# A change to a kernel

A Trainium2 kernel in raw Bass. Each change is traced through the code before it is run; then its result is given, and at the end why.

## The inputs

From the reference program:

~~~python
D_MODEL = 1024
BATCH = 1
SEQ = 256
DEPTH = 1
D_MIX = D_MODEL
ATTN_HEADS = 8
HEAD_DIM = 64
D_ATTN = ATTN_HEADS * HEAD_DIM
CONV_GROUPS = 8
D_CONV = D_MIX - D_ATTN
CONV_WIDTH = 3
IDX_HEADS = 8
IDX_DIM = 64
MAX_TOPK = 256
Q_BLOCK = 128
PEER_HEADS = 8
PEER_KEYS = 128
PEER_EXPERTS = PEER_KEYS * PEER_KEYS
PEER_HALF = 128
PEER_QDIM = 2 * PEER_HALF
PEER_TOPK = 16
EPS = 1e-6
SPLITS = [D_ATTN, D_ATTN, D_ATTN, D_CONV, D_CONV, D_CONV, IDX_HEADS * IDX_DIM, IDX_DIM, IDX_HEADS]
D_IN = sum(SPLITS)
GRID_W = 64
CTX_LEN = 256
RET_HEADS = 4
RET_DK = 256
RET_DV = 512
RET_CHUNK = 128
FOURIER_GROUPS = 4
FOURIER_DG = 256
D_FF = 2816
ROPE_BASE = 10000.0
N_MOD = 9
RET_QK = RET_HEADS * RET_DK
RET_V = RET_HEADS * RET_DV
FOURIER_W = FOURIER_GROUPS * FOURIER_DG
IN_COLS = 2 * RET_QK + 2 * RET_V + FOURIER_W + 2 * D_MODEL
_drawn_inputs = setup_inputs
def setup_inputs(seed=0):
    out = dict(first_inputs(seed))
    for name, value in second_inputs(seed + 1).items():
        if name != "x":
            out[name + "_2"] = value
    return out
def setup_inputs(seed=0):
    import zlib
    import numpy as np
    out = dict(_drawn_inputs(seed))
    spreads = {}
    factors = {'norm2_w': 3.5,
     'q_norm_w': 8.0,
     'k_norm_w': 8.0,
     'conv_b': 8.0,
     'attn_out_norm_w': 3.962,
     'conv_out_norm_w': 4.451,
     'c_ctx_2': 5.199,
     'b_ada_2': 3.814,
     'norm_ffn1_2': 8.0,
     'norm_mix_2': 8.0,
     'decay_bwd_2': 21.36,
     'ret_gn_w_2': 26.01,
     'norm_ffn2_2': 30.93,
     'norm_final_2': 7.905}
    for name, (base, spread) in spreads.items():
        noise = np.random.default_rng([zlib.crc32(name.encode()), seed]).standard_normal(out[name].shape)
        drawn = base * np.exp(spread * noise) if base else spread * noise
        out[name] = __import__('jax').numpy.asarray(drawn.astype(out[name].dtype))
    for name, factor in factors.items():
        out[name] = (out[name] * factor).astype(out[name].dtype)
    return out
~~~

## The kernel

This version passes the check below. Parts that the changes do not touch are left out, as marked.

~~~python
from contextlib import ExitStack
import numpy as np
import concourse.bass as bass
from concourse import mybir
ALU = mybir.AluOpType
ACT = mybir.ActivationFunctionType
F32 = mybir.dt.float32
F32R = mybir.dt.float32r
U32 = mybir.dt.uint32
AX_X = mybir.AxisListType.X
P = 128
D = 1024
KD = D // P
L = 256
NT = L // P
EPS = 1e-6
BANKS = 8
BANK = 512
HEADS, HD = 8, 64
ATT = HEADS * HD
KA = ATT // P
TOPK = L // 4
PH, PK, PSEL = 8, 128, 16
# ... lines 24 to 64 left out
def shape_constants():
# ... lines 66 to 79 left out
    row, col = (tok // 64).astype(np.float32), (tok % 64).astype(np.float32)
# ... lines 81 to 83 left out
    late = np.concatenate([decay, dft, rope, xi], 1)
# ... lines 85 to 120 left out
def program(nc, dram, out):
# ... lines 122 to 129 left out
    with ExitStack() as ctx:
        def sb(name, width, dt=F32):
            return ctx.enter_context(nc.sbuf_tensor(name, [P, width], dt))
# ... lines 133 to 136 left out
        def sem(name):
            if name not in sems:
                sems[name] = ctx.enter_context(nc.semaphore(name))
            return sems[name]
        psum = ctx.enter_context(nc.psum_tensor("psum", [P, BANKS, BANK], F32))
        ring, ring_r = twin("ring", RING * SLAB)
        x_t = sb("x_t", KD * L)[:].rearrange("p (k t) -> p k t", k=KD)
        h_words, h_words_r = twin("h_t", KD * L)
        h_t, h_lo = (t[:].rearrange("p (k t) -> p k t", k=KD) for t in (h_words, h_words_r))
        prm = sb("prm", PARAM_W)
        early = sb("early", EARLY_W)
        ones = sb("ones", P)
# ... lines 149 to 153 left out
        rstd = sb("rstd", L)
# ... lines 155 to 162 left out
        def param(name):
            at, w = PARAM_AT[name]
            return prm[:, at:at + w]
# ... lines 166 to 168 left out
        ident = const("ident")
        silu_v = silu[:, 0:24].rearrange("p (k s) -> p k s", s=3)
        scale_of = {}
# ... lines 172 to 197 left out
        sq1 = arena[:, G0 + 13064:G0 + 15112].rearrange("p (k t) -> p k t", k=KD)
# ... lines 199 to 229 left out
        stat = small[:, 2568:2584]
# ... lines 231 to 240 left out
        sq2 = small[:, 0:2048].rearrange("p (k t) -> p k t", k=KD)
# ... lines 242 to 281 left out
        group_done = sem("group_done")
        drained = {"act": sem("act_drained"), "dve": sem("dve_drained")}
# ... lines 284 to 286 left out
        groups, index, bank_of, done_at = [], {}, {}, {}
        cycle, at_bank, tenant = list(range(BANKS)), [0], {}
# ... lines 289 to 295 left out
        def emptied(name):
            _, who, count = groups[index[name]]
            return drained[who], count
        block = ctx.enter_context(nc.Block())
        @block.tensor
        def _(pe):
            def begin(name, who):
                bank = cycle[at_bank[0] % len(cycle)]
                at_bank[0] += 1
                if bank in tenant:
                    pe.wait_ge(*tenant[bank])
                count = 1 + sum(g[1] == who for g in groups)
                index[name] = len(groups)
                bank_of[name] = bank
                groups.append((name, who, count))
                tenant[bank] = (drained[who], count)
                return psum[:, bank, :]
            def end(ins):
                ins.then_inc(group_done, 1)
# ... lines 315 to 323 left out
            def release():
                slab_free[used[0] - 1] = (group_done, len(groups))
                while used[0] in early_used:
                    used[0] += 1
            def late_mod_row(m):
                n = late_mods[m]
                pe.wait_ge(landed[slots[n][0]], 16 * slots[n][1])
                row_of(m, ring[:, slots[n][0] * SLAB:(slots[n][0] + 1) * SLAB])
                slab_free[n] = (group_done, len(groups))
                early_used.add(n)
            def gap_mod_row(m):
                j, use = (m - GAP) % 4, (m - GAP) // 4
                pe.wait_ge(gap_landed[j], 16 * (use + 1))
# ... lines 337 to 342 stand in the diff
                for k in range(kb):
                    last = mm(o[:, 0:L], ones[:], sq[:, k, :], k == 0, k == kb - 1)
                end(last)
            turned = [0]
            def mod_turn(m):
                pe.wait_ge(*emptied(f"row{m}"))
                o = begin(f"mod{m}", "act")
                a, w = (0, 1) if MODS[m][0] == "w_ada" else (1, 2)
                for j in range(4):
                    last = mm(o[:, j * w:(j + 1) * w], mod_row_at(m)[:, j * P:(j + 1) * P], const("pick3")[:, a:a + w], True, True)
                end(last)
                turned[0] += 1
# ... lines 355 to 357 left out
            def row_of(m, slab):
                w = slab.rearrange("p (k n) -> p k n", k=KD)
                o = begin(f"row{m}", "act")
                for k in range(KD):
                    g = 32 * (k % 4)
                    last = mm(o[g:g + 32, 0:BANK], silu[:, 3 * k:3 * k + 32], w[:, k, :], k < 4, k >= 4)
# ... lines 364 to 376 left out
            def piece_end(ins, name=None):
                if name:
                    end(ins)
                    piece_of[name] = len(piece_read)
                    piece_read.append((group_done, len(groups)))
                else:
                    mid[0] += 1
                    ins.then_inc(piece_done, 1)
                    piece_read.append((piece_done, mid[0]))
                n = pieces[len(piece_read) - 1][0]
                if len(piece_read) == len(pieces) or pieces[len(piece_read)][0] != n:
                    assert used[0] == n
                    used[0] += 1
                    release()
            def three(o, w_hi, w_lo, a_hi, a_lo, first, last):
# ... lines 392 to 398 stand in the diff
                    for j in range(2):
                        for part in range(kb // KD):
                            (k0, k1, _, _), w_hi, w_lo = next_piece()
                            for k in range(k0, k1):
                                if k in need:
                                    pe.wait_ge(*need.pop(k))
                                last = three(o[:, j * L:(j + 1) * L], w_hi[:, k - k0, :], w_lo[:, k - k0, :],
# ... lines 406 to 411 stand in the diff
                    for part in range(4):
                        (k0, k1, _, _), w_hi, w_lo = next_piece()
                        for t in range(NT):
                            ts = slice(t * P, (t + 1) * P)
                            for k in range(k0, k1):
                                mm(o[t], h_hi[:, k, ts], w_hi[:, k - k0, :], k == 0, False)
                                mm(o[t], h_lo[:, k, ts], w_hi[:, k - k0, :], False, False)
                                last = mm(o[t], h_hi[:, k, ts], w_lo[:, k - k0, :], False, k == KD - 1)
                            if part == 3 and t < NT - 1:
                                end(last)
                        piece_end(last, f"{tag}{NT * i + NT - 1}" if part == 3 else None)
                    piece_of[f"{tag}{NT * i}"] = piece_of[f"{tag}{NT * i + 1}"]
            def norm_need(m):
# ... lines 425 to 431 stand in the diff
                        name = f"{tag}_{'ab'[half]}{i}"
                        o = begin(name, who)
                        for j in range(2):
                            _, w_hi, w_lo = next_piece()
                            for k in range(KD):
                                if k in need:
                                    pe.wait_ge(*need.pop(k))
                                last = three(o[:, j * L:(j + 1) * L], w_hi[:, k, :], w_lo[:, k, :], h_hi[:, k, :],
                                             h_lo[:, k, :], k == 0, k == KD - 1)
                            piece_end(last, name if j else None)
                    for m in turns[2 * i:2 * i + 2]:
                        mod_turn(m)
                for i in range(8):
                    o = begin(f"{tag}_y{i}", "dve")
                    for part in range(3):
                        (k0, k1, _, _), w_hi, w_lo = next_piece()
                        if i == 0:
                            pe.wait_ge(sem("hid_split"), 11 * f + k1 // 2)
                        for k in range(k0, k1):
# ... lines 451 to 469 stand in the diff
            w = next_slab("w_idx", 0).rearrange("p (k n) -> p k n", k=KD)
            o = begin("ik", "act")
            for k in range(KD):
                last = mm(o[:, 0:L], w[:, k, 0:P], h_t[:, k, :], k == 0, k == KD - 1)
            end(last)
            o = begin("iw", "act")
            for t in range(NT):
                for k in range(KD):
                    last = mm(o[:, t * 8:t * 8 + 8], h_t[:, k, t * P:(t + 1) * P], w[:, k, P:P + 8], k == 0, k == KD - 1)
            end(last)
            release()
            pe.wait_ge(*emptied("ik"))
            for t in range(NT):
                for h in range(8):
                    r = 64 * (h % 2)
                    n = (t + 1) * P
                    o = begin(f"is{t}_{h}", "act")
                    end(mm(o[:, 0:n], iq_t[r:r + 64, h // 2, t * P:(t + 1) * P], ik_t[r:r + 64, 0:n], True, True))
            split_feature("q", 2, h1_hi, h_lo_1, "act")
            split_feature("k", 2, h1_hi, h_lo_1, "act")
# ... lines 490 to 513 left out
            for t in range(NT):
                pe.wait_ge(sem("probs"), t + 1)
                for i in range(2 * (t + 1)):
                    o = begin(f"pt{t}_{i}", "act")
                    for j in range(4):
                        h, s = divmod(4 * i + j, t + 1)
                        last = nc.tensor.transpose(o[:, j * P:(j + 1) * P], probs[t][:, h, s * P:(s + 1) * P], ident)
                    end(last)
# ... lines 522 to 524 left out
            for j in range(KA):
                o = begin(f"pv{j}", "act")
                for h in (2 * j, 2 * j + 1):
                    c = (h % 2) * L
                    last = mm(o[:, c:c + P], v_n[:, 0, j * P:(j + 1) * P], p_t0[:, h, :], True, True)
                    for s in range(2):
                        last = mm(o[:, c + P:c + L], v_n[:, s, j * P:(j + 1) * P], p_t1[:, h, s, :], s == 0, s == 1)
                end(last)
            mod_steps(8, 10)
# ... lines 534 to 541 stand in the diff
                split_feature("pq", 2, lambda k: h_hi_2[:, k, :], h_lo_2, "act", need=need, start=2 * i)
                need = None
                if i == 0:
                    pe.wait_ge(sem("subkeys"), 16)
                pe.wait_ge(*emptied(f"pq{2 * i + 1}"))
                for t in range(NT):
                    o = begin(f"ks{t}_{i}", "act")
                    for j in range(4):
                        hp = 4 * i + j
                        last = mm(o[:, j * P:(j + 1) * P], pq_t[:, hp, t * P:(t + 1) * P], subkeys[:, hp, :], True, True)
                    end(last)
            pe.wait_ge(sem("h_n2"), 1)
            for t in range(NT):
                for i in range(2):
                    o = begin(f"ht{t}_{i}", "act")
                    for j in range(4):
                        last = nc.tensor.transpose(o[:, j * P:(j + 1) * P], h_t[:, 4 * i + j, t * P:(t + 1) * P], ident)
                    end(last)
# ... lines 560 to 644 left out
            for n in range(BATCHES):
# ... lines 646 to 650 left out
                if b == 0:
                    for bank in sum_banks[t]:
                        pe.wait_ge(*tenant[bank])
                pe.wait_ge(sem("diag"), n + 1)
                for half, bank in enumerate(sum_banks[t]):
                    last = mm(psum[:, bank, :], diag[:, n % (GBUF // 2), :],
                              rows[BATCH * n % GBUF][:, D + half * BANK:D + (half + 1) * BANK], b == 0, b == PER_TILE - 1)
                last.then_inc(sem("row_free_pe"), 1)
                if b == PER_TILE - 1:
                    for bank in sum_banks[t]:
                        tenant[bank] = (sem("experts"), t + 1)
            assert next(ctx_chunks, "none") == "none" and taken_chunks == CTX_CHUNKS
            cycle[:] = range(BANKS)
            gap_mod_row(22)
# ... lines 665 to 677 stand in the diff
            split_feature("f", 4, h_hi_of, h_lo, "act")
            pe.wait_ge(*emptied("f3"))
            pe.wait_ge(sem("dft"), 16)
            for t in range(NT):
                for g in range(FG):
                    o = begin(f"z{t}_{g}", "act")
                    for k in range(2):
                        last = mm(o[:, 0:BANK], f_t[:, 2 * g + k, t * P:(t + 1) * P],
                                  dft[:, k, :, :].rearrange("p a c -> p (a c)"), k == 0, k == 1)
                    end(last)
            pe.wait_ge(*emptied("z1_3"))
            for i in range(4):
                o = begin(f"mx{i}", "dve")
                for j in range(2):
                    n = 0
                    for t in range(NT):
                        for a in range(2):
                            last = mm(o[:, j * L:(j + 1) * L], dft_z[:, t, i, a, j * P:(j + 1) * P], dft[:, t, a, :],
# ... lines 696 to 698 left out
            split_feature("pf", 4, lambda k: mixed_hi[:, k, :], mixed_lo, "dve",
                          need={k: emptied(f"mx{k // 2}") for k in range(0, KD, 2)})
# ... lines 701 to 705 left out
            def scores(h):
                for name, keys in (("sc", rk_t), ("cs", kc_t)):
# ... lines 708 to 712 left out
                    end(last)
            scores(0)
            for h in range(RH):
                for t in range(NT):
                    o = begin(f"o{h}_{t}", "dve")
                    for name, weights_, values in (("sc", sc_t, rv), ("cs", cs_t, vc)):
                        pe.wait_ge(*emptied(f"{name}{h}"))
                        for s in range(NT):
                            last = mm(o[:, 0:DV], weights_[h % 2][:, s, t * P:(t + 1) * P], values[:, s, h * DV:(h + 1) * DV],
                                      name == "sc" and s == 0, name == "cs" and s == 1)
                    end(last)
                if h + 1 < RH:
                    scores(h + 1)
                for t in range(NT):
                    pe.wait_ge(*emptied(f"o{h}_{t}"))
                    o = begin(f"ot{h}_{t}", "dve")
                    for j in range(4):
                        last = nc.tensor.transpose(o[:, j * P:(j + 1) * P], o_n[t][:, j * P:(j + 1) * P], ident)
                    end(last)
# ... lines 732 to 742 stand in the diff
            sp.dma_start(prm[:], dram["params"]).then_inc(sem("params"), 16)
            for n, (name, i, words) in enumerate(slabs):
                slot, _, replaced = slots[n]
                if slabs[n][:2] == ("peer_wq", 1):
                    sp.wait_ge(sem("y_mix"), 2 * KA)
# ... lines 748 to 755 left out
                if n == 1:
                    sp.dma_start(x_t.rearrange("p k t -> p (k t)"), dram["x"]).then_inc(sem("x_landed"), 16)
                    sp.dma_start(early[:], dram["early"]).then_inc(sem("early_landed"), 16)
                if n == second_at + SPLIT_RING - 1:
# ... lines 760 to 764 left out
                    for dst, at, w in ((late_decay, 0, LATE_DECAY), (rope, LATE_DECAY + LATE_DFT, LATE_ROPE),
                                       (late_xi, LATE_DECAY + LATE_DFT + LATE_ROPE, LATE_XI)):
                        s = "p m t i -> p (m t i)" if w == LATE_DECAY else "p a t -> p (a t)"
                        sp.dma_start(dst.rearrange(s), dram["late"][:, at:at + w]).then_inc(sem("late"), 16)
                    for j in range(2):
                        sp.wait_ge(group_done, index[f"row{GAP + j}"] + 1)
                        sp.dma_start(gap_slab[j], dram["w_ada_2"][MODS[GAP + 4 + j][1]]).then_inc(gap_landed[j], 16)
                    sp.wait_ge(group_done, index["row27"] + 1)
                    sp.dma_start(dft.rearrange("p k a c -> p (k a c)"),
                                 dram["late"][:, LATE_DECAY:LATE_DECAY + LATE_DFT]).then_inc(sem("dft"), 16)
            sp.wait_ge(sem("out_ready"), 1)
            sp.dma_start(out, h_t.rearrange("p k t -> p (k t)")).then_inc(sem("stored"), 16)
# ... lines 777 to 806 left out
        @block.scalar
        def _(act):
            taken, roots = [0], [0]
            def root(ap):
# ... lines 811 to 816 stand in the diff
                    i = hi_count[0]
                    hi_count[0] += 1
                    if i >= PIECES:
                        act.wait_ge(*piece_read[i - PIECES])
# ... lines 821 to 828 left out
            def take(name):
                _, who, count = groups[index[name]]
                if name in piece_of:
                    ahead(name)
                taken[0] += 1
                assert who == "act" and count == taken[0], (name, who, count, taken[0])
                act.wait_ge(group_done, index[name] + 1)
                return psum[:, bank_of[name], :]
            def drain(ins):
                ins.then_inc(drained["act"], 1)
            def flat(ap):
                return ap.rearrange("p a t -> p (a t)")
            def copy_out(name, dst, func=ACT.Copy, width=BANK, scale=1.0):
                drain(nc.scalar.activation(dst, take(name)[:, 0:width], func, scale=scale))
            def square(tag, dst, src, kb):
                nc.scalar.activation(flat(dst[:, 0:kb, :]), flat(src), ACT.Square).then_inc(sem("sq_" + tag), 1)
            def normed_hi(m, shift, hi):
                for k in range(KD):
                    act.wait_ge(sem("h_scaled"), KD * m + k + 1)
# ... lines 848 to 850 left out
            def mod_row_of(m):
                if 2 <= m < GAP:
                    act.wait_ge(group_done, index[f"mod{m - 2}"] + 1)
# ... lines 854 to 868 left out
            def norm_hi(tag, m, shift, names, sq=sq2, hi=h_hi, then=(), row=None):
                for k in range(KD):
                    if names:
                        name = names[k * len(names) // KD]
                        ahead(name)
                        act.wait_ge(*emptied(name))
# ... lines 875 to 883 stand in the diff
                h, a = divmod(n, 2)
                if n >= 2:
                    act.wait_ge(sem("decay_used"), n - 1)
                nc.scalar.activation(decay_tmp[:, a], late_decay[:, a].rearrange("p t i -> p (t i)"), ACT.Exp,
                                     scale=lg[:, 4 * a + h:4 * a + h + 1]).then_inc(sem("decay_exp"), 1)
            def xi_of(h):
# ... lines 890 to 893 left out
                for a in range(2):
                    last = nc.scalar.activation(xi[:, h % 2, a, :], late_xi[:, a, :], ACT.Exp,
                                                scale=lg[:, 4 * a + h:4 * a + h + 1])
                last.then_inc(sem("xi"), 1)
            def split_ff_act(tag, f, turns):
                for i in range(12):
                    if i < 11:
                        for m in turns[2 * i - 2:2 * i] if i else ():
                            mod_turned(m)
                        drain(nc.scalar.activation(flat(hid[:, 2 * i:2 * i + 2, :]), take(f"{tag}_a{i}"), ACT.Silu))
# ... lines 904 to 910 left out
                        act.wait_ge(*emptied(f"{tag}_b{i - 1}"))
                        nc.scalar.activation(flat(hid_hi[:, 2 * i - 2:2 * i, :]), flat(hid[:, 2 * i - 2:2 * i, :]),
                                             ACT.Copy).then_inc(sem("hid_hi"), 1)
            act.wait_ge(sem("params"), 16)
# ... lines 915 to 927 stand in the diff
            copy_out("ik", ik_t, width=L)
            copy_out("iw", iw.rearrange("p t h -> p (t h)"), width=16)
            for t in range(NT):
# ... lines 931 to 935 left out
            for a, tag in ((0, "q"), (1, "k")):
                for i in range(2):
                    o = take(f"{tag}{i}")
                    nc.scalar.activation(flat(raw[:, a, 2 * i:2 * i + 2, :]), o, ACT.Copy)
                    drain(nc.scalar.activation(flat(raw_sq[:, a, 2 * i:2 * i + 2, :]), o, ACT.Square))
            for i in range(2):
                copy_out(f"cc{i}", flat(gate_c[:, 2 * i:2 * i + 2, :]))
            for a in range(2):
                for i in range(2):
                    root(flat(raw_sq[:, a, 2 * i:2 * i + 2, :]))
# ... lines 946 to 950 left out
            for t in range(NT):
                act.wait_ge(sem("shifted"), t + 1)
                nc.scalar.activation(probs[t], probs[t], ACT.Exp, scale=ATT_SCALE).then_inc(sem("exped"), 1)
# ... lines 954 to 962 left out
            for j in range(KA):
                o = take(f"pv{j}")
                nc.scalar.activation(y_att[0:64, j, :], o[0:64, 0:L], ACT.Copy)
                drain(nc.scalar.activation(y_att[64:128, j, :], o[64:128, L:2 * L], ACT.Copy))
            mod_steps(8, 10)
            act.wait_ge(sem("y_mix"), KA)
            act.wait_ge(drained["act"], taken[0])
            square("att", sq1, y_att, KA)
            nc.scalar.activation(flat(h_hi_1[:, KA:KD, :]), flat(y_mix[:, KA:KD, :]), ACT.Copy).then_inc(sem("y_hi"), 1)
            root(rstd[:])
            for j in range(KA):
                act.wait_ge(sem("y_mix"), KA + j + 1)
# ... lines 975 to 988 left out
            def context():
# ... lines 990 to 994 left out
                for i in range(11):
# ... lines 996 to 998 left out
                    drain(nc.scalar.activation(flat(hid_c[:, 2 * i:2 * i + 2, :]), take(f"fc_a{i}"), ACT.Silu))
# ... lines 1000 to 1015 left out
            def gate_and_diagonal(n):
# ... lines 1017 to 1019 left out
                for s in (1, 0):
                    nc.scalar.activation(weights[:, n % 8, s:s + 1], gate[:, BATCH * n + s:BATCH * n + s + 1], ACT.Identity,
                                         scale=acts[:, n % 8, s:s + 1]).then_inc(sem("weights"), 1)
                act.wait_ge(sem("weights"), BATCH * (n + 1))
                act.wait_ge(sem("row_free_pe"), n + 1)
                nc.scalar.activation(diag[:, n % (GBUF // 2), :], ident, ACT.Identity,
                                     scale=weights[:, n % 8, 0:1]).then_inc(sem("diag"), 1)
            act.wait_ge(sem("lg"), 1)
            for a in range(2):
                for t in range(NT):
                    at = EARLY_AT["age"][0] + 2 * a + t
                    for h in range(RH):
                        c = (a * NT + t) * RH + h
                        last = nc.scalar.activation(fade[:, c:c + 1], early[:, at:at + 1], ACT.Exp,
                                                    scale=lg[:, 4 * a + h:4 * a + h + 1])
# ... lines 1035 to 1057 left out
            act.wait_ge(sem("late"), 48)
# ... lines 1059 to 1066 left out
            for t in range(NT):
                for g in range(FG):
                    o = take(f"z{t}_{g}")
                    nc.scalar.activation(dft_z[:, t, g, 0, :], o[:, 0:256], ACT.Copy)
                    drain(nc.scalar.activation(dft_z[:, t, g, 1, :], o[:, 256:512], ACT.Copy, scale=-1.0))
            for i in range(4):
                act.wait_ge(group_done, index[f"mx{i}"] + 1)
# ... lines 1074 to 1084 left out
            for h in range(RH):
                for t in range(NT):
                    root(stat[:, 8:9])
# ... lines 1088 to 1095 left out
                                     ACT.Copy).then_inc(sem("m_hi"), 1)
            norm_hi("x3", 4, mod2_v[:, 6, :, 0], [f"w2o{i}" for i in range(4)], row=29)
            split_ff_act("f2", 1, (29,))
            norm_hi("fin", None, None, [f"f2_y{i}" for i in range(8)])
# ... lines 1100 to 1106 stand in the diff
                steps[s.name] = steps.get(s.name, 0) + 1
                v.wait_ge(s, steps[s.name])
            lo_count = [first_pieces]
            def split_until(q):
# ... lines 1111 to 1119 left out
            def take(name):
                _, who, count = groups[index[name]]
                if name in piece_of:
                    ahead(name)
                taken[0] += 1
                assert who == "dve" and count == taken[0], (name, who, count, taken[0])
                v.wait_ge(group_done, index[name] + 1)
                return psum[:, bank_of[name], :]
            def drain(ins):
                step(ins, drained["dve"])
            def flat(ap):
                return ap.rearrange("p a t -> p (a t)")
            TT, TS, STT = nc.vector.tensor_tensor, nc.vector.tensor_scalar, nc.vector.scalar_tensor_tensor
# ... lines 1133 to 1142 stand in the diff
                step(TT(dst, src, rstd[:].unsqueeze(1).to_broadcast([P, KD, L]), ALU.mult))
                for k in range(KD):
                    last = TS(dst[:, k, :], dst[:, k, :], scale_of[tag][:, k:k + 1], shift[:, k:k + 1], ALU.mult, ALU.add)
                    if k < KD - 1:
                        last.then_inc(chain, 1)
                        steps[chain.name] += 1
                step(last, sem("h_" + tag))
            def rest(dst, src, hi, s):
# ... lines 1151 to 1164 stand in the diff
                        v.wait_ge(sem("h_hi"), KD * m + b + 1)
                        STT(lo[:, b, :], h_t[:, b, :], shift[:, b:b + 1], hi[:, b, :].bitcast(F32), ALU.add,
                            ALU.subtract).then_inc(sem("h_split"), 1)
                if lo is not h_lo:
                    v.wait_ge(sem("h_split"), KD * (m + 1))
                    for k in range(KD):
                        TS(h_t[:, k, :], h_t[:, k, :], shift[:, k:k + 1], None, ALU.add).then_inc(sem("h_whole"), 1)
                    v.wait_ge(sem("h_whole"), KD * (m + 1))
                    step(nc.vector.memset(stat[:, 0:1], 0.0), sem("h_" + tag))
            def decay(n):
# ... lines 1175 to 1180 left out
                else:
                    step(TT(decay_tmp[:, 1], decay_tmp[:, 1], mask, ALU.mult))
                    step(TT(flat(decay_t[:, h]), flat(decay_t[:, h]), decay_tmp[:, 1], ALU.add), sem("decay_used"))
            def fade_scores(h):
                v.wait_ge(sem("fade"), 1)
                v.wait_ge(sem("xi"), h + 1)
                for t in range(NT):
                    c = [(a * NT + t) * RH + h for a in range(2)]
                    step(TS(ctx_decay[:, h, t, :], xi[:, h % 2, 0, :], fade[:, c[0]:c[0] + 1], None, ALU.mult))
                    step(STT(ctx_decay[:, h, t, :], xi[:, h % 2, 1, :], fade[:, c[1]:c[1] + 1], ctx_decay[:, h, t, :],
                             ALU.mult, ALU.add), sem("ctx_decay") if t == NT - 1 else chain)
# ... lines 1192 to 1195 left out
            def split_ff_dve(tag, f, gate):
                for i in range(12):
# ... lines 1198 to 1202 left out
                    if i < 11:
# ... lines 1204 to 1206 left out
                        drain(TT(hb, hb, o, ALU.mult))
# ... lines 1208 to 1215 left out
                for i in range(8):
                    drain(STT(x_t[:, i, :], take(f"{tag}_y{i}")[:, 0:L], gate[:, i:i + 1], x_t[:, i, :],
# ... lines 1218 to 1222 left out
            def residual(names, dst, gate, per):
                n = 0
                for name in names:
                    o = take(name)
                    for j in range(per):
                        ins = STT(dst[:, n, :], o[:, j * L:(j + 1) * L], gate[:, n:n + 1], dst[:, n, :], ALU.mult, ALU.add)
# ... lines 1229 to 1231 left out
                    drain(ins)
            nc.vector.memset(silu[:, 24:56], 0.0).then_inc(sem("silu_pad"), 1)
            step(nc.vector.memset(ones[:], 1.0), sem("ones"))
            v.wait_ge(sem("params"), 16)
            step(STT(lg_z, param("decay"), -1.0, param("decay"), ALU.mult, ALU.max), sem("lg_abs"))
# ... lines 1237 to 1250 left out
            step(STT(lg, lg_s, -2.0, lg_e, ALU.mult, ALU.add), sem("lg"))
# ... lines 1252 to 1255 left out
            for t in range(NT):
# ... lines 1257 to 1259 left out
                for h in range(8):
                    v.wait_ge(*emptied(f"is{t}_{h}"))
                    if h == 0:
                        ins = TS(idx[:, t, 0:n], relu[:, (8 * t + h) % 4, 0:n], iw[:, t, 0:1], None, ALU.mult)
                    else:
                        ins = STT(idx[:, t, 0:n], relu[:, (8 * t + h) % 4, 0:n], iw[:, t, h:h + 1], idx[:, t, 0:n],
                                  ALU.mult, ALU.add)
                    step(ins, sem("relu_used"))
# ... lines 1268 to 1277 left out
            for a, tag, dst in ((0, "q", q_t), (1, "k", k_t)):
                for i in range(2):
                    rs = flat(raw_sq[:, a, 2 * i:2 * i + 2, :])
                    root(f"{tag}ss{i}", rs, BANK, HD)
                    step(STT(flat(dst[:, 2 * i:2 * i + 2, :]), flat(raw[:, a, 2 * i:2 * i + 2, :]),
                             param(f"{tag}_norm_w")[:, 0:1], rs, ALU.mult, ALU.mult), sem("qk_ready"))
            for i in range(2):
                o = take(f"cx{i}").rearrange("p (j t) -> p j t", j=2)
                v.wait_ge(*emptied(f"cc{i}"))
                drain(TT(padded[:, 2 * i:2 * i + 2, 2:2 + L], gate_c[:, 2 * i:2 * i + 2, :], o, ALU.mult))
# ... lines 1288 to 1293 left out
            for i in range(2):
                o = take(f"cb{i}")
                yc = flat(y_conv[:, 2 * i:2 * i + 2, :])
                drain(TT(yc, yc, o, ALU.mult))
            step(nc.vector.memset(stat[:, 0:1], 0.0), sem("y_conv"))
            def logits(t):
                n, per = (t + 1) * P, 4 // (t + 1)
                for i in range(2 * (t + 1)):
                    o = take(f"at{t}_{i}").rearrange("p (h s) -> p h s", h=per)
                    first = 4 * (i // 2) + i % 2
                    drain(TT(probs[t][:, first:first + 2 * per - 1:2, :], o,
# ... lines 1305 to 1333 left out
            def top16(rows_of):
# ... lines 1335 to 1340 left out
                for n, stage in enumerate(stages):
                    for r, row in enumerate(rows_of):
                        if n:
                            v.wait_ge(chain, mark[r])
                        stage(*row).then_inc(chain, 1)
                        steps[chain.name] = mark[r] = steps.get(chain.name, 0) + 1
                v.wait_ge(chain, steps[chain.name])
            def choose_experts(t):
# ... lines 1349 to 1352 left out
                hi = half_i.rearrange("p (a n) -> p a n", a=2)
                hid_ = half_id.rearrange("p (a n) -> p a n", a=2)
                two = [P, 2, PSEL, PSEL]
                for g in range(PH // 2):
# ... lines 1357 to 1361 left out
                    step(TT(combo.rearrange("p h (i j) -> p h i j", i=PSEL),
                            tv[:, hs, 0, :].unsqueeze(3).to_broadcast(two), tv[:, hs, 1, :].unsqueeze(2).to_broadcast(two),
                            ALU.add), sem("combined"))
# ... lines 1365 to 1392 left out
            def expert_residual(t):
                for i in range(2):
                    o = take(f"yt{t}_{i}")
                    for j in range(4):
                        k = 4 * i + j
                        xs = x_t[:, k, t * P:(t + 1) * P]
                        ins = STT(xs, o[:, j * P:(j + 1) * P], mod1[:, 40 + k:41 + k], xs, ALU.mult, ALU.add)
                        if j < 3:
                            step(ins)
                    drain(ins)
            def context():
# ... lines 1404 to 1413 left out
                for i in range(11):
# ... lines 1415 to 1418 left out
                    drain(TT(hb, hb, o, ALU.mult))
                for i in range(8):
                    yield done_at[f"fc_y{i}"] + 1
                    drain(STT(ctx_t[:, i, :], take(f"fc_y{i}")[:, 0:L], half_gate["ctx1"][:, i:i + 1], ctx_t[:, i, :],
# ... lines 1423 to 1441 left out
            def sum_batch(n):
                t, b = divmod(n, PER_TILE)
                v.wait_ge(sem("weights"), BATCH * n + 1)
                STT(y_of[t], rows[(BATCH * n + 1) % GBUF][:, D:2 * D], weights[:, n % 8, 1:2], y_of[t],
                    ALU.mult, ALU.add).then_inc(sem("row_free_dve"), 1)
# ... lines 1447 to 1450 left out
            for n in range(BATCHES):
# ... lines 1452 to 1463 left out
                if b == PER_TILE - 1:
                    v.wait_ge(sem("row_free_pe"), GBUF // 2 + n + 1)
                    for half, bank in enumerate(sum_banks[t]):
                        y = y_of[t][:, half * BANK:(half + 1) * BANK]
                        step(TT(y, y, psum[:, bank, :], ALU.add), sem("experts") if half else chain)
# ... lines 1469 to 1471 left out
            step(nc.vector.memset(stat[:, 0:1], 0.0), sem("experts_added"))
            split_until(first_pieces + PIECES - 1)
            split_modulated("x1", 2, param("norm_ffn1_2"), mod2_v[:, 1, :, 0], mod2_v[:, 0, :, 0])
            v.wait_ge(sem("late"), 48)
# ... lines 1476 to 1478 left out
            for i in range(4):
                o = take(f"mx{i}")
                v.wait_ge(sem("mixed_hi"), i + 1)
                drain(TT(flat(mixed_lo[:, 2 * i:2 * i + 2, :]), o, flat(mixed_hi[:, 2 * i:2 * i + 2, :]).bitcast(F32),
                         ALU.subtract))
            v.wait_ge(*emptied("gf3"))
            for i in range(4):
                drain(TT(flat(m_t[:, 2 * i:2 * i + 2, :]), flat(sig[:, 2 * i:2 * i + 2, :]), take(f"pf{i}"), ALU.mult))
# ... lines 1487 to 1489 left out
            for tag, dst, scale in (("rq", rq_t, DK ** -0.5), ("rk", rk_t, 1.0)):
                for h in range(RH):
# ... lines 1492 to 1494 left out
                    drain(STT(rope_tmp, o, scale, sin, ALU.mult, ALU.mult))
# ... lines 1496 to 1500 left out
            def split_gated(h):
                v.wait_ge(sem("rg_hi"), h + 1)
                blocks = slice(4 * h, 4 * h + 4)
# ... lines 1504 to 1506 left out
            def decay_scores(h):
                drain(TT(flat(sc_t[h % 2]), take(f"sc{h}"), flat(decay_t[:, h]), ALU.mult))
                drain(TT(flat(cs_t[h % 2]), take(f"cs{h}"), flat(ctx_decay[:, h]), ALU.mult))
            decay_scores(0)
            for h in range(RH):
                for t in range(NT):
# ... lines 1513 to 1517 left out
                    drain(TS(o_n[t], o, stat[:, 6:7], stat[:, 8:9], ALU.subtract, ALU.mult))
# ... lines 1519 to 1522 left out
                for t in range(NT):
                    o = take(f"ot{h}_{t}")
                    for j in range(4):
                        k = 4 * h + j
                        g = rg_t[:, k, t * P:(t + 1) * P]
                        ins = STT(g, o[:, j * P:(j + 1) * P], param("ret_gn_w_2")[:, k:k + 1], g, ALU.mult, ALU.mult)
                        if j < 3:
                            step(ins)
                    drain(ins)
                step(nc.vector.memset(stat[:, 9:10], 0.0), sem("turned"))
            split_gated(RH - 1)
            v.wait_ge(*emptied("ga3"))
            def split_merged(i):
                v.wait_ge(sem("m_hi"), i + 1)
                two = slice(2 * i, 2 * i + 2)
                rest(flat(m_lo[:, two, :]), flat(m_t[:, two, :]), flat(mixed_hi[:, two, :]), "m_split")
            for i in range(4):
                s = flat(sig[:, 2 * i:2 * i + 2, :])
                m = flat(m_t[:, 2 * i:2 * i + 2, :])
                drain(TT(s, s, take(f"pr{i}"), ALU.mult))
                step(TT(m, m, s, ALU.add), sem("merged"))
                if i:
                    split_merged(i - 1)
            split_merged(3)
# ... lines 1547 to 1555 stand in the diff
    k, n = w.shape
    return np.ascontiguousarray(w.reshape(k // P, P, n // width, width).transpose(2, 1, 0, 3)).reshape(
        n // width, P, k // P * width)
def _columns(vec):
# ... lines 1560 to 1562 left out
def _ffn_pairs(w13):
    w = np.asarray(w13)[0]
    w = w.reshape(D, 2, FF // 256, 256).transpose(0, 2, 1, 3).reshape(D, 2 * FF)
    return _tiles(w, 512)
def _pairs_apart(w):
    return w.reshape(D, RH, DK // 2, 2).transpose(0, 1, 3, 2).reshape(D, RH * DK)
def kernel(**inputs):
# ... lines 1570 to 1572 left out
    early, late = shape_constants()
# ... lines 1574 to 1612 left out
~~~

## The check

Each version is built for the chip and then run in the instruction-level simulator with its race detector on. The run must end, and the outputs must be finite and agree with the reference within bounds. A version can fail by a data race, a semaphore race, a deadlock, NaN or inf, wrong values, a read of memory that it has not written, or a refusal by the build. The simulator fills memory that was never written with NaN and refuses most reads of bytes that still belong to an earlier tile. The race detector takes semaphore waits and drains, with what follows from them, as order. Queue order serves between TensorE's matmuls and transposes, except in the row-tile case below; on another engine it does not order a compute instruction's write after an earlier compute instruction's read, whatever the distance. It also counts as data races, when nothing orders them, two engines on one PSUM bank and 32-partition quadrant, reads included; two matmuls from different row tiles of one tiling mode into one bank and quadrant; and two Pool instructions in which different Q7 cores both read or both write the same 16 partitions, the cores being counted from each operand's start partition. A wait on an engine's compute instruction covers its earlier compute instructions. Most reads of SBUF or PSUM bytes last written under another tensor's name are refused, padding included.

## Change 1, to the kernel above

~~~diff
--- before.py
+++ after.py
@@ -337,6 +337,36 @@
                 row_of(m, gap_slab[j])
             def mm(o, a, b, first, last):
                 return nc.tensor.matmul(o, a, b, start=first, stop=last)
+            def hold():
+                bank = cycle[at_bank[0] % len(cycle)]
+                at_bank[0] += 1
+                if bank in tenant:
+                    pe.wait_ge(*tenant[bank])
+                return bank
+            def settle(name, who, bank, ins, freed=None):
+                index[name], bank_of[name] = len(groups), bank
+                groups.append((name, who, 1 + sum(g[1] == who for g in groups)))
+                tenant[bank] = freed or (drained[who], groups[-1][2])
+                end(ins)
+            sums_at = {}
+            def token_sums(tag, blocks, sq=sq2):
+                if tag not in sums_at:
+                    sums_at[tag] = hold()
+                o = psum[:, sums_at[tag], :]
+                for k in blocks:
+                    pe.wait_ge(sem("sq_" + tag), k + 1)
+                    for t in range(NT):
+                        last = mm(o[:, t:t + 1], sq[:, k, t * P:(t + 1) * P], ones[:, 0:1], k == t == 0, k == KD - 1 and t == NT - 1)
+                if KD - 1 in blocks:
+                    settle("ss_" + tag, "dve", sums_at[tag], last)
+            spread = [0]
+            def spread_root(tag, freed):
+                bank = hold()
+                spread[0] += 1
+                for t in range(NT):
+                    pe.wait_ge(sem("root_diag"), NT * (spread[0] - 1) + t + 1)
+                    last = mm(psum[:, bank, t * P:(t + 1) * P], ones[:], rstd[:, t * P:(t + 1) * P], True, True)
+                settle("rs_" + tag, "norm", bank, last, freed)
             def squares(tag, sq, kb):
                 pe.wait_ge(sem("sq_" + tag), 1)
                 o = begin("ss_" + tag, "dve")
@@ -392,7 +422,7 @@
                 mm(o, w_hi, a_hi, first, False)
                 mm(o, w_hi, a_lo, False, False)
                 return mm(o, w_lo, a_hi, False, last)
-            def split_feature(tag, count, hi, lo, who, kb=KD, need=None, start=0):
+            def split_feature(tag, count, hi, lo, who, kb=KD, need=None, start=0, after=None, m=0, sq=sq2, row=None):
                 need = need or {}
                 for n in range(start, start + count):
                     o = begin(f"{tag}{n}", who)
@@ -406,6 +436,13 @@
                                              hi(k), lo[:, k, :], k == 0, k == kb - 1)
                             ends = j == 1 and part == kb // KD - 1
                             piece_end(last, f"{tag}{n}" if ends else None)
+                    if after and n:
+                        token_sums(after, [2 * n - 2, 2 * n - 1], sq)
+                if after:
+                    token_sums(after, [KD - 2, KD - 1], sq)
+                    if row:
+                        late_mod_row(row)
+                    spread_root(after, (sem("h_scaled"), KD * (m + 1)))
             def split_token(tag, count, h_hi, h_lo):
                 for i in range(count):
                     o = [begin(f"{tag}{NT * i + t}", "act") for t in range(NT)]
@@ -425,7 +462,7 @@
                 return {k: (sem("h_split"), KD * m + k + 1) for k in range(KD)}
             def h_hi_of(k):
                 return h_hi[:, k, :]
-            def split_feed_forward(tag, m, f, turns=()):
+            def split_feed_forward(tag, m, f, after, turns=(), row=None):
                 need = norm_need(m)
                 for i in range(11):
                     for half, who in ((0, "act"), (1, "dve")):
@@ -451,19 +488,20 @@
                             last = three(o[:, 0:L], w_hi[:, k - k0, :], w_lo[:, k - k0, :], hid_hi[:, k, :],
                                          hid_lo[:, k, :], k == 0, k == KF - 1)
                         piece_end(last, f"{tag}_y{i}" if part == 2 else None)
-            def squares_by_block(tag, sq=sq2):
-                o = begin("ss_" + tag, "dve")
-                for k in range(KD):
-                    pe.wait_ge(sem("sq_" + tag), k + 1)
-                    last = mm(o[:, 0:L], ones[:], sq[:, k, :], k == 0, k == KD - 1)
-                end(last)
+                    if i:
+                        token_sums(after, [i - 1])
+                token_sums(after, [KD - 1])
+                if row:
+                    late_mod_row(row)
+                spread_root(after, (sem("h_scaled"), KD * (m + 2)))
             pe.wait_ge(sem("ones"), 1)
             pe.wait_ge(sem("silu_c"), 2)
             pe.wait_ge(sem("silu_pad"), 1)
             mod_row_of(0)
             pe.wait_ge(sem("early_landed"), 16)
             mod_steps(1, 4)
-            squares("n1", sq1, KD)
+            token_sums("n1", range(KD), sq1)
+            spread_root("n1", (sem("h_scaled"), KD))
             h1_hi = lambda k: h_hi_1[:, k, :]
             split_feature("iq", 2, h1_hi, h_lo_1, "act", need=norm_need(0))
             pe.wait_ge(sem("h_n1"), 1)
@@ -534,8 +572,8 @@
             squares("att", sq1, KA)
             mod_steps(10, 13)
             split_feature("wo", 4, lambda k: h_hi_1[:, k, :], y_mix_lo, "dve",
-                          need={k: (sem("y_split"), (k + 2) if k < KA else 1) for k in range(KD)})
-            squares_by_block("n2", sq1)
+                          need={k: (sem("y_split"), (k + 2) if k < KA else 1) for k in range(KD)},
+                          after="n2", m=1, sq=sq1)
             mod_steps(13, 15)
             need = norm_need(1)
             for i in range(4):
@@ -665,13 +703,12 @@
             expert_turn(1)
             gap_mod_row(23)
             mod_turn(22)
-            squares_by_block("x1")
+            token_sums("x1", range(KD))
             mod_turn(23)
+            spread_root("x1", (sem("h_scaled"), 3 * KD))
             for m in range(24, 28):
                 gap_mod_row(m)
-            split_feed_forward("f1", 2, 0, turns=(24, 25, 26, 27))
-            squares_by_block("x2")
-            late_mod_row(28)
+            split_feed_forward("f1", 2, 0, "x2", (24, 25, 26, 27), 28)
             split_feature("gf", 1, h_hi_of, h_lo, "act", need=norm_need(3))
             mod_turn(28)
             split_feature("gf", 3, h_hi_of, h_lo, "act", start=1)
@@ -732,11 +769,8 @@
             split_feature("pr", 4, lambda k: rg_hi[:, k % 4 // 2, k // 4, k % 2, :], rg_lo, "dve", kb=16,
                           need={4 * h: (sem("rg_split"), h + 1) for h in range(RH)})
             split_feature("w2o", 4, lambda k: mixed_hi[:, k, :], m_lo, "dve",
-                          need={2 * i: (sem("m_split"), i + 1) for i in range(4)})
-            squares_by_block("x3")
-            late_mod_row(29)
-            split_feed_forward("f2", 4, 1, turns=(29,))
-            squares_by_block("fin")
+                          need={2 * i: (sem("m_split"), i + 1) for i in range(4)}, after="x3", m=4, row=29)
+            split_feed_forward("f2", 4, 1, "fin", (29,))
             assert used[0] == len(slabs)
         @block.sync
         def _(sp):
@@ -811,6 +845,12 @@
                 roots[0] += 1
                 act.wait_ge(sem("root_in"), roots[0])
                 nc.scalar.activation(ap, ap, ACT.Sqrt).then_inc(sem("root_out"), 1)
+            def root_diagonals():
+                roots[0] += 1
+                act.wait_ge(sem("root_in"), roots[0])
+                for t in range(NT):
+                    nc.scalar.activation(rstd[:, t * P:(t + 1) * P], ident, ACT.Sqrt,
+                                         scale=stat[:, 10 + t:11 + t]).then_inc(sem("root_diag"), 1)
             hi_count = [0]
             def split_until(q):
                 while hi_count[0] <= q:
@@ -875,9 +915,9 @@
                     nc.scalar.activation(sq[:, k, :], x_t[:, k, :], ACT.Square).then_inc(sem("sq_" + tag), 1)
                 for turn in then:
                     mod_turned(turn)
-                root(rstd[:])
                 if row:
                     mod_row_of(row)
+                root_diagonals()
                 if m is not None:
                     normed_hi(m, shift, hi)
             def decay_exp(n):
@@ -915,13 +955,14 @@
             nc.scalar.activation(silu_v[:, :, 0], param("c"), ACT.Silu).then_inc(sem("silu_c"), 1)
             nc.scalar.activation(silu_v[:, :, 1:3], param("c2").rearrange("p (k s) -> p k s", s=2), ACT.Silu).then_inc(sem("silu_c"), 1)
             act.wait_ge(sem("x_landed"), 16)
-            square("n1", sq1, x_t, KD)
+            for k in range(KD):
+                nc.scalar.activation(sq1[:, k, :], x_t[:, k, :], ACT.Square).then_inc(sem("sq_n1"), 1)
             act.wait_ge(sem("lg_abs"), 1)
             nc.scalar.activation(lg_e, lg_z, ACT.Exp, scale=-1.0).then_inc(sem("lg_exp"), 1)
             mod_steps(0, 3, False)
             split_until(PIECES - 1)
             mod_steps(3, 4)
-            root(rstd[:])
+            root_diagonals()
             normed_hi(0, mod1[:, 0:8], h_hi_1)
             for i in range(2):
                 copy_out(f"iq{i}", flat(iq_t[:, 2 * i:2 * i + 2, :]))
@@ -1100,7 +1141,7 @@
             assert taken[0] == sum(g[1] == "act" for g in groups)
         @block.vector
         def _(v):
-            taken, steps, roots = [0], {}, [0]
+            taken, steps, roots, outs = [0], {}, [0], [0]
             chain = sem("dve_step")
             def step(ins, s=chain):
                 ins.then_inc(s, 1)
@@ -1133,10 +1174,19 @@
             def rooted(dst):
                 roots[0] += 1
                 step(nc.vector.reciprocal(dst, dst), sem("root_in"))
-                v.wait_ge(sem("root_out"), roots[0])
+                outs[0] += 1
+                v.wait_ge(sem("root_out"), outs[0])
             def root(name, dst, width, n):
                 drain(TS(dst, take(name)[:, 0:width], 1.0 / n, EPS, ALU.mult, ALU.add))
                 rooted(dst)
+            def root_in(tag):
+                two = stat[:, 10:12]
+                drain(TS(two, take("ss_" + tag)[:, 0:NT], 1.0 / D, EPS, ALU.mult, ALU.add))
+                roots[0] += 1
+                step(nc.vector.reciprocal(two, two), sem("root_in"))
+            def root_spread(tag):
+                v.wait_ge(group_done, index["rs_" + tag] + 1)
+                return psum[:, bank_of["rs_" + tag], 0:L]
             def modulated(tag, src, dst, weight, scale, shift):
                 step(STT(scale_of[tag], scale, 1.0, weight, ALU.add, ALU.mult))
                 root("ss_" + tag, rstd[:], L, D)
@@ -1151,14 +1201,15 @@
                 step(TT(dst, src, hi.bitcast(F32), ALU.subtract), sem(s))
             def split_modulated(tag, m, weight, scale, shift, hi=h_hi, lo=h_lo, late=None):
                 if late:
-                    root("ss_" + tag, rstd[:], L, D)
+                    root_in(tag)
                     late()
                 step(STT(scale_of[tag], scale, 1.0, weight, ALU.add, ALU.mult))
                 if not late:
-                    root("ss_" + tag, rstd[:], L, D)
+                    root_in(tag)
+                rs = root_spread(tag)
                 for k in range(KD + 2):
                     if k < KD:
-                        STT(h_t[:, k, :], x_t[:, k, :], scale_of[tag][:, k:k + 1], rstd[:], ALU.mult,
+                        STT(h_t[:, k, :], x_t[:, k, :], scale_of[tag][:, k:k + 1], rs, ALU.mult,
                             ALU.mult).then_inc(sem("h_scaled"), 1)
                     if k >= 2:
                         b = k - 2
@@ -1547,9 +1598,10 @@
             residual([f"w2o{i}" for i in range(4)], x_t, mod2_v[:, 5, :, 0], 2)
             split_modulated("x3", 4, param("norm_ffn2_2"), mod2_v[:, 7, :, 0], mod2_v[:, 6, :, 0])
             split_ff_dve("f2", 1, half_gate["x3"])
-            root("ss_fin", rstd[:], L, D)
+            root_in("fin")
+            rs = root_spread("fin")
             for k in range(KD):
-                step(STT(h_t[:, k, :], x_t[:, k, :], param("norm_final_2")[:, k:k + 1], rstd[:], ALU.mult, ALU.mult),
+                step(STT(h_t[:, k, :], x_t[:, k, :], param("norm_final_2")[:, k:k + 1], rs, ALU.mult, ALU.mult),
                      sem("out_ready") if k == KD - 1 else chain)
             assert taken[0] == sum(g[1] == "dve" for g in groups)
 def _tiles(w, width):
~~~

### Trace

1. Hunks in order.
   - PE gains `hold`, `settle`, `token_sums` and `spread_root`. They touch bank rotation, `tenant`, `groups`, `root_diag` and `rstd`.
   - `split_feature` gains `after`, `m`, `sq` and `row`, with sums between groups.
   - `split_feed_forward` gains `after` and `row`; its y loop calls `token_sums`, and `squares_by_block` goes.
   - Call sites for n1, n2, x1, x2, x3 and fin change, and rows 28 and 29 move before the spread.
   - ACT gets `root_diagonals`, `norm_hi` takes the row first, and n1 squares are issued per block.
   - DVE gets `outs`, `root_in` on `stat[:, 10:12]` and `root_spread`. Its scaling STTs now read PSUM.

2. Arithmetic. `mm(o[:, t:t+1], sq[:, k, t*P:(t+1)*P], ones[:, 0:1], ...)` contracts 128 feature partitions and gives a [128 tokens, 1] column. Over k=0..7 that is the sum over 1024 features. `root_in` forms 1/(mean+EPS) in two columns. `root_diagonals` computes sqrt(ident * scale): the diagonal is rstd of token 128t+p, the rest sqrt(0)=0. `ones.T @ diag` puts rstd[j] on every partition at column 128t+j. The result equals the old layout.

3. Does column 1 accumulate onto stale data, since only `k == t == 0` starts? The first matmul, k=0 t=0, clears the bits of the whole bank on all four quadrants. It sets those of column 0 only. k=0 t=1 finds its bit clear and overwrites; k=1..7 add. The Trainium skill's PSUM page states this rule for the whole 2 KiB bank. A start flag on t=1 would have cleared column 0's bit. In `spread_root` both matmuls start, but each is complete alone and data stays. Both are closed.

4. Can another group take the held bank before `settle` updates `tenant`? In the feed forward the hold falls at i=1 as bank b. y2..y7 take b+1..b+6, and ss settles on b. With row 28, the row takes b+7 and the spread's hold returns to b, waiting for ss's DVE drain. That drain is `TS(two, ...)`, which needs no PE work after ss. For fin the spread takes b+7. In wo and w2o only two begins intervene, for x1 one. No reuse occurs with eight banks; for wo three suffice.

5. Counts. `settle` computes `index = len(groups)` at the end, so ss of x2 follows `f1_y7`, as DVE takes it. "norm" groups raise `group_done` without touching act or dve counts. While y3 is open, ss is not yet in `groups`, so a `release` inside y3 names a count that y3's end reaches.

6. Freed thresholds: n1 8, n2 with m=1 16, x1 24, x2 `KD*(2+2)`=32, x3 with m=4 40. DVE has raised `h_scaled` to exactly these after its eighth read of each spread bank. For fin the tenant is 48, never reached, because the final STTs use `chain`/`out_ready`. Nothing begins after fin, so no wait uses it.

7. Root semaphores. ACT `roots` counts both kinds against `root_in`; DVE raises `root_in` once per kind. `root_out` is raised only by ordinary `root`, and DVE waits on `outs`, advanced only in `rooted`. `root_diag` rises by 2 per norm. PE waits 1,2 for n1, 3,4 for n2 and 11,12 for fin. The numbers agree.

8. Hazards on `rstd` and `stat`. The next ACT write of `rstd` waits for `root_in`. DVE raised that after its wait on the previous `rs_` group, so PE's reads are over. The att and context norms write `rstd` from DVE after the same wait. ACT's reads of `stat[:, 10:12]` precede `root_diag`, then PE's group, then the next DVE `TS`. `drain` waits before the reciprocal. Printed uses of `stat` are columns 0, 6, 8 and 9; lines 1513-1517, which may use others, are not printed.

9. First read of `ident` on ACT for n1: was `early` loaded? PE waits `early_landed` before ss_n1, DVE waits that group, and ACT waits DVE's `root_in`. The chain holds.

10. Deadlock in wo: after wo1 PE waits `sq_n2` >= 2. ACT needs wo0 emptied, DVE needs group wo0, already ended. After wo2 it needs wo1's residual, and the last sums need wo3's. In the y loop, after y1 it needs y0; after y7, y6; then the tail needs y7. None needs a PE instruction behind the wait. `ahead(name)` adds waits on piece reads and slab landings; its bodies and the ring constants are not printed, so a stall there is unproved.

11. Deadlock at the spreads. For x1 PE emits `mod_turn(23)` before the spread, so an ACT `then` on that turn is served first. For rows 28 and 29 PE emits the row before the spread and ACT takes it before `root_diagonals`: the two moves match. For n2 PE's `mod_steps(13, 15)` now follows the spread. ACT would hang only if it took row 13 inside `norm_hi` before its root; that call is not printed.

12. Ordering formerly given by `root_out`. DVE's writes of `h_t` now follow `rs_`, which follows `root_diag`, so earlier ACT reads are covered. PE's earlier reads of `h_hi` are covered by the `rs_` wait too. `late()` runs before that wait; its body is not printed, yet it is a separate callable whose place suggests waits of its own. Nothing printed shows a missing one.

13. Legality. The STT has one PSUM tensor, `rs`, with `x_t` in SBUF and a pointer scalar, which is within the one-PSUM-input rule. Single-column fp32 matmuls already occur in `mod_turn`. All of columns 0:L of the bank are written before DVE reads. `sq2` is rewritten only after the previous sums were drained.

14. No fault is met on the printed lines. The riskiest new access is DVE's repeated read of the `rs_` bank while PE goes on. It is closed by `v.wait_ge(group_done, index["rs_" + tag] + 1)` at the front and the `h_scaled` tenant behind. The residual risk is a hang or a race in unprinted `ahead`, `late` or n2 call lines. The forecast is a pass.

Verdict before the run: it passes the check (chance of passing: 80 in 100).

### Result

The version deadlocked.

~~~text
DeadlockException: Deadlock detected!
simulate(): machine quiescent with 8 timeline(s) still parked — deadlock:
  Core 0: PE waits for DVE, DVE waits for ACT, ACT waits for PE.
  The program has branches, so an instruction said to be still to come may never run.
  Core 0: PE is stuck at I-5338 (EventSemaphore, just before kernel.py:339): h_scaled (Sem127) is 32 and must be >= 232. DVE I-16390 (TensorScalarPtr, kernel.py:1212) would add 1, but comes 309 instructions after I-15832, where DVE is stuck; 7 more instructions would add to it.
  Core 0: DVE is stuck at I-15832 (TensorTensor, kernel.py:1156): hi_made (Sem119) is 136 and must be >= 137. ACT I-12291 (Activation, kernel.py:865) would add 1, but comes 1 instruction after I-12290, where ACT is stuck; 155 more instructions would add to it.
  Core 0: ACT is stuck at I-12290 (EventSemaphore, just before kernel.py:865): piece_done (Sem121) is 71 and must be >= 72. PE I-5362 (Matmult, kernel.py:339) would add 1, but comes 24 instructions after I-5338, where PE is stuck; 91 more instructions would add to it.
  Core 0: SP is stuck at I-9677 (DMACopy, kernel.py:789): group_done (Sem100) is 228 and must be >= 230. PE I-5387 (Matmult, kernel.py:339) would add 1, but comes 48 instructions after I-5338, where PE is stuck; 113 more instructions would add to it.
  Core 0: PL is stuck at I-16686 (EventSemaphore): barrier_Pool_Activation_PE_DVE_SP_gather (Sem96) is 0 and must be >= 4. ACT I-16677 (Drain, just after kern
~~~

## Trying a fix

PE waits for `h_scaled` >= 232, while DVE has raised it to 32 and only eight increments remain. In `split_feed_forward`, `for m in turns[2 * i:2 * i + 2]` rebinds parameter `m`. For f1 it ends as 27, so the added `spread_root(after, (sem("h_scaled"), KD * (m + 2)))` records 8 * 29 = 232 instead of 32. A later tenant wait stops PE; ACT waits for `piece_done` 72 (71), DVE for ACT's `hi_made` 137 (136), SP for `group_done` 230 (228). The Pool line is cut off. Step 6 used the argument's value. The repair preserves `m` through the loop; renaming its variable also mends f2, where 29 gives 248 instead of 48. `split_feature` never rebinds its `m`.

~~~diff
--- before.py
+++ after.py
@@ -477,6 +477,6 @@
                                              h_lo[:, k, :], k == 0, k == KD - 1)
                             piece_end(last, name if j else None)
-                    for m in turns[2 * i:2 * i + 2]:
-                        mod_turn(m)
+                    for turn in turns[2 * i:2 * i + 2]:
+                        mod_turn(turn)
                 for i in range(8):
                     o = begin(f"{tag}_y{i}", "dve")
~~~

With `m` left at 2, the x2 spread's tenant asks for 32, the value `h_scaled` already holds at the stop, so PE can go on and free ACT, DVE and SP. The turns and their order are unchanged, and no count or space is added. For fin the recorded 48 is never waited on. The remaining risk is a fault in x3 or fin, which had not run; their printed order matches the earlier norms. Chance of passing: 90 in 100.

The patched version passed the check.

The pass confirms the cause: with `turn` as the loop's name the run ends and the outputs agree; the patched version was not run on a chip. The patch cures the fault. It corrects the f1 threshold, leaves the turns and their order alone, adds no wait and gives up no part of the change. The same two lines serve f2, whose recorded count no later group waits for, so the pass does not test that count.

## Why change 1 failed

The rule that decides the case is Python's: a `for` loop assigns its variable in the enclosing function, so a loop that is named like a parameter and runs at least once replaces the parameter for whatever runs later in that call. Before the change the shadowing did no harm, because `need = norm_need(m)` read `m` ahead of the loop and nothing read it afterwards.

A chip would be harmed too: the code emits a wait that no increment can meet, and the Trainium skill's page on debugging hangs names unsatisfiable semaphore waits as a cause. No chip run is shown.

The trace in hindsight. Step 6 went wrong. It wrote "x2 `KD*(2+2)`=32", taking `m` from the call `split_feed_forward("f1", 2, 0, "x2", (24, 25, 26, 27), 28)` without following it through the body to the new use. The same step's 48 for fin is false as well, though harmless, since no later group reuses that bank.

Step 14 is false in saying that no fault is met on the printed lines, and in placing the residual risk of a hang in unprinted ones. The `h_scaled` tenant does keep PE off the `rs_x2` bank while DVE reads it, but with the rebound `m` it never lets PE back on. Step 4's count of one `begin` for x1 is wrong too, without effect: `token_sums("x1", range(KD))` holds and settles its bank in one call, and `mod_turn(23)` begins its group only after that. Step 10 tested the waits inside the y loop and was not contradicted by the message, but the later wait on the bank's tenant was left to step 6's numbers.

To carry over. When a change adds a use of a parameter in a Python function that generates the program, check every loop and assignment that can run between entry and that use for a rebinding of the name, then compute what depends on it, such as a semaphore threshold, from the value that the name holds there.
